# A change to a kernel

A Trainium2 kernel in Tile. Each change is traced through the code before it is run; then its result is given, and at the end why.

## The inputs

From the reference program:

~~~python
D_MODEL = 1024
BATCH = 1
SEQ = 512
DEPTH = 1
RET_HEADS = 4
RET_QK_DIM = 128
RET_V_DIM = 256
RET_CHUNK = 128
RET_QK_WIDTH = RET_HEADS * RET_QK_DIM
RET_V_WIDTH = RET_HEADS * RET_V_DIM
ROPE_BASE = 10000.0
SGU_GROUPS = 4
SGU_GROUP_DIM = 256
SGU_CHUNK = 128
SGU_WIDTH = SGU_GROUPS * SGU_GROUP_DIM
IN_WIDTHS = (RET_QK_WIDTH, RET_QK_WIDTH, RET_V_WIDTH, RET_V_WIDTH, SGU_WIDTH, SGU_WIDTH, D_MODEL, D_MODEL)
IN_WIDTH = 7168
IN_SPLITS = (512, 1024, 2048, 3072, 4096, 5120, 6144)
PEER_HEADS = 8
PEER_N_KEYS = 128
PEER_N_EXPERTS = PEER_N_KEYS * PEER_N_KEYS
PEER_KEY_DIM = 256
PEER_HALF = PEER_KEY_DIM // 2
PEER_TOPK = 16
PEER_TOKEN_BLOCK = 128
N_MOD = 6
EPS = 1e-6
kernel_name = "hybrid_retention_sgu_peer_block"
_first_inputs = setup_inputs
_narrow_inputs = setup_inputs
~~~

The reference program's inputs, by name, type and shape:

~~~text
x: float32 [1, 512, 1024]
c: float32 [1, 1024]
w_ada: float32 [1, 1024, 6144]
b_ada: float32 [1, 6144]
norm1_g: float32 [1, 1024]
w_in: float32 [1, 1024, 7168]
ret_gn_g: float32 [1, 1024]
sgu_ln_g: float32 [1, 1024]
sgu_ln_b: float32 [1, 1024]
sgu_w: float32 [1, 4, 128, 128]
sgu_b: float32 [1, 4, 128]
w_ret_out: float32 [1, 1024, 1024]
w_sgu_out: float32 [1, 1024, 1024]
w_out: float32 [1, 1024, 1024]
norm2_g: float32 [1, 1024]
peer_w_q: float32 [1, 1024, 2048]
peer_sub_keys: float32 [1, 8, 2, 128, 128]
peer_u: float32 [1, 16384, 1024]
peer_v: float32 [1, 16384, 1024]
final_g: float32 [1024]
~~~

## The kernel

This version passes the check below. Parts that the changes do not touch are left out, as marked.

~~~python
from contextlib import ExitStack
import numpy as np
import concourse.bass as bass
import concourse.tile as tile
from concourse import mybir
from concourse._compat import with_exitstack
from concourse.masks import make_identity
F32 = mybir.dt.float32
F32R = mybir.dt.float32r
F16 = mybir.dt.float16
BF16 = mybir.dt.bfloat16
I32 = mybir.dt.int32
U32 = mybir.dt.uint32
AF = mybir.ActivationFunctionType
OP = mybir.AluOpType
AX = mybir.AxisListType
S, D = 512, 1024
NT = S // 128
ND = D // 128
H = 4
# ... lines 21 to 28 stand in the diff
TB = 32
TO = 16
GSC = 2.0 ** 14
GPU = 0.75
LA = 2
PRE = 4
RAMP = 0.5
class Stream:
    def __init__(self, nc, pool):
        self.nc, self.pool, self.units = nc, pool, []
        self.ra, self.sa = 5, 3
        self.nd = self.ns = self.ng = 0
        self.raw, self.hl = {}, {}
    def add(self, ap, prep=None):
        self.units.append((ap, prep))
    def dma(self, upto):
        while self.nd < min(upto, len(self.units)):
            t = self.pool.tile([128, 1024], F32, name="raw", tag="raw", bufs=5)
# ... lines 47 to 54 left out
    def split(self, upto):
        while self.ns < min(upto, len(self.units)):
# ... lines 57 to 60 left out
            h = self.pool.tile([128, 1024], F32R, name="wh", tag="wh", bufs=4)
            l = self.pool.tile([128, 1024], F32R, name="wl", tag="wl", bufs=4)
            self.nc.scalar.copy(h, r)
# ... lines 64 to 66 left out
            self.hl[k] = (h, l)
            self.ns += 1
    def get(self):
        k = self.ng
        self.ng += 1
        self.dma(k + self.ra)
        self.split(k + self.sa)
        self.split(k + 1)
        return self.hl.pop(k)
def plan():
    steps, bq, dq, pend = [], [], [], []
    t = {"P": 0.0, "V": 0.0, "n": 0, "credit": 0.0, "go": False}
    def ahead():
        while pend and pend[0][0] <= t["P"]:
            _, st, c = pend.pop(0)
            steps.append(st)
# ... lines 83 to 89 stand in the diff
    def pump():
        while (bq or dq) and t["V"] <= t["P"] + 6.0:
            if t["credit"] >= 1.0:
                t["credit"] -= 1.0
                steps.append(("gather",))
                t["V"] += 1.3
                continue
            st, c, after = (bq or dq).pop(0)
            while len(pend) > 1:
                steps.append(pend[0][1])
                t["P"] = max(t["P"], pend[0][0]) + pend[0][2]
                pend.pop(0)
            steps.append(st)
            if st[0] == "gstart":
                t["go"] = True
            t["V"] = max(t["V"], t["P"] - 2.0) + c
            if after is not None:
                pend.append((t["V"] + 1.0, after[0], after[1]))
    def score(hp):
        steps.append(("score", hp))
        t["P"] += 0.9
        dq.append((("st1", hp), 3.2, None))
        if hp % 2:
            dq.append((("st2", hp // 2), 3.4, None))
        if hp % 4 == 3:
            bq.append((("bst1", hp // 4), 4.2, None))
            bq.append((("bst2", hp // 4), 2.4, None))
    ahead()
    ahead()
    steps.append(("chainB",))
    ahead()
    for g in range(4):
        for u in range(4):
            if g and u:
                score(4 * (g - 1) + u)
            steps.append(("q", g, u))
            t["P"] += 5.2
            t["V"] += 1.15
            if g and not u:
                score(4 * (g - 1))
            pump()
    for u in range(4):
        score(12 + u)
    bq.append((("blist", 0), 4.0, None))
    bq.append((("blist", 1), 3.4, None))
    bq.append((("blist", 2), 4.2, None))
    bq.append((("gstart",), 0.0, None))
# ... lines 137 to 143 stand in the diff
    while bq or dq:
        pump()
        if bq or dq:
            ahead()
    while pend:
        ahead()
    for _ in range(t["n"] % 2):
        ahead()
    return steps, t["n"]
@with_exitstack
def block_kernel(ctx: ExitStack, tc: tile.TileContext, a, out, dbg=None):
    nc = tc.nc
    V, A, P, T = nc.vector, nc.scalar, nc.gpsimd, nc.tensor
    def pool(name, bufs=1, side=None, space=None):
        kw = {} if space is None else {"space": space}
        return tc.tile_pool(name=name, bufs=bufs, side=side, reuse_waits="tile", **kw) if space is None \
            else tc.tile_pool(name=name, bufs=bufs, **kw)
    def dump(name, ap, slot=None):
        if dbg is not None and name in dbg:
            nc.sync.dma_start(dbg[name] if slot is None else dbg[name][slot], ap)
    psum = ctx.enter_context(pool("psum", bufs=8, space=bass.MemoryType.PSUM))
    cp = ctx.enter_context(pool("cp"))
    dr = ctx.enter_context(pool("dr", space=bass.MemoryType.DRAM))
# ... lines 167 to 174 left out
    def rsqrt(p, dst, src, n, mul, tag):
# ... lines 176 to 178 left out
        A.activation(w, src, AF.Sqrt, scale=mul, bias=epsb)
        V.tensor_scalar(m, src, mul, EPS, op0=OP.mult, op1=OP.add)
# ... lines 181 to 186 left out
        V.tensor_scalar(w, w, -0.5, 1.5, op0=OP.mult, op1=OP.add)
        V.tensor_tensor(dst, w, r, op=OP.mult)
    wt = ctx.enter_context(pool("wt"))
    big_p = ctx.enter_context(pool("big"))
    tmp2 = ctx.enter_context(pool("tmp2"))
    tmp_cm = pool("tmp"); tmp = tmp_cm.__enter__()
    def big(shape, dt, name):
        return big_p.tile(shape, dt, name=name, tag="big", bufs=6)
# ... lines 195 to 205 left out
    def ada_dma(k, where=None, eng=None):
        ada_raw[k] = []
        for h in range(2):
            t = where[:, h] if where is not None else tmp.tile([128, 4, 256], F32, name="ada", tag="ada", bufs=4)
            (eng or P).dma_start(t, a["w_ada"][k, h])
            ada_raw[k].append(t)
    def ada_acc(k):
        acc = [tmp.tile([128, 256], F32, name="acc%d" % h, tag="acc", bufs=4) for h in range(2)]
        raw = ada_raw.pop(k)
        for j in range(4):
            for h in range(2):
                kc = 4 * h + j
                if j == 0:
                    A.activation(acc[h], raw[h][:, j, :], AF.Copy, scale=cT[:, kc:kc + 1])
                else:
                    V.scalar_tensor_tensor(acc[h], raw[h][:, j, :], cT[:, kc:kc + 1], acc[h], op0=OP.mult, op1=OP.add)
        V.tensor_tensor(acc[0], acc[0], acc[1], op=OP.add)
        return acc[0]
    mod = cp.tile([128, 4, 8], F32, name="mod")
    def ada_sum(acc, which, d, gcol):
        ps = bank()
        for s in range(2):
            T.matmul(ps[:, s:s + 1], acc[:, s * 128:(s + 1) * 128], ones[:, 0:1], start=True, stop=True)
        b = mod[:, 2 * which:2 * which + 2, d]
        V.tensor_tensor(b, ps[:, 0:2], cols[:, gcol + 1:gcol + 3, d], op=OP.add)
        V.tensor_scalar(mod[:, 2 * which + 1, d:d + 1], mod[:, 2 * which + 1, d:d + 1], 1.0, cols[:, gcol, d:d + 1],
                        op0=OP.add, op1=OP.mult)
    gates = cp.tile([128, 2, D], F32, name="gates")
    def gate_sum(acc, which, q):
        ps = bank()
        T.matmul(ps[:, 0:256], ones, acc, start=True, stop=True)
        g = gates[:, which, q * 256:(q + 1) * 256]
        V.tensor_tensor(g, ps[:, 0:256], g, op=OP.add)
    GQ, GK, GV, GG, GU, GSV, GA, GB = 0, 1, 2, 4, 6, 8, 10, 12
    ws = Stream(nc, wt)
    def add_group(w, g):
        for u in range(4):
            ws.add(w[g, u])
    def add_two(w, prep=None):
        for u in range(4):
            for g in range(2):
                ws.add(w[g, u], None if prep is None else (lambda r, g=g: prep(r, g)))
# ... lines 248 to 257 left out
    def gate_prep(r, g):
        V.tensor_tensor(r.rearrange("p (a n) -> p a n", a=2), r.rearrange("p (a n) -> p a n", a=2),
                        gates[:, 0:1, g * 512:(g + 1) * 512].to_broadcast([128, 2, 512]), op=OP.mult)
    add_two(a["w_out"], gate_prep)
    steps, NAH = plan()
    NCH = 128
    items = []
    ia, jf = 0, NAH
    while ia < NAH or jf < NCH:
        if jf < NCH and (jf < NAH + PRE or (jf - NAH - PRE) * (NAH - 6) < ia * (NCH - NAH - PRE)):
            items.append((jf, True))
            jf += 1
        else:
            items.append((ia, False))
            ia += 1
    for st in steps:
        if st[0] == "U":
            ws.add(a["uT"][st[1]])
        elif st[0] == "q":
            ws.add(a["w_q"][st[1], st[2]])
    for i in range(PRE):
        ws.add(a["uT"][items[i][0]])
    for i in range(NCH):
        if PRE <= i + LA < NCH and items[i + LA][1]:
            ws.add(a["uT"][items[i + LA][0]])
        ws.add(a["v"][items[i][0] * 128:(items[i][0] + 1) * 128, :])
    def unit_mm(mode, u, wH, wL, sH, sL, targets, dds=(0, 1)):
        wH = wH.rearrange("p (a n) -> p a n", a=2)
        wL = wL.rearrange("p (a n) -> p a n", a=2)
        for ps, b in targets:
            ab = slice(b * 128, (b + 1) * 128)
            for dd in dds:
                d = 2 * u + dd
                st, sp = (d == 0), (d == 7)
                if mode == "nat":
                    T.matmul(ps, sH[:, d, ab], wH[:, dd, :], start=st, stop=False)
                    T.matmul(ps, sH[:, d, ab], wL[:, dd, :], start=False, stop=False)
                    T.matmul(ps, sL[:, d, ab], wH[:, dd, :], start=False, stop=sp)
                else:
                    T.matmul(ps, wH[:, dd, ab], sH[:, d, :], start=st, stop=False)
                    T.matmul(ps, wH[:, dd, ab], sL[:, d, :], start=False, stop=False)
                    T.matmul(ps, wL[:, dd, ab], sH[:, d, :], start=False, stop=sp)
# ... lines 300 to 308 left out
        for ps, b in banks:
            evict(b, ps)
    xn = big([128, NT, D], F32, "xn")
    stage = [big([128, 2, 2, 4, 256], F32, "stage") for _ in range(3)]
# ... lines 313 to 327 left out
    for t in range(NT):
        scr = tmp2.tile([128, D], BF16, name="scr4", tag="t2", bufs=5)
        A.activation(scr, xn[:, t, :], AF.Square, accum_out=ss[:, t:t + 1])
    rsqrt(cp, rs, ss, NT, 1.0 / D, "rq")
# ... lines 332 to 336 left out
    hH = big([128, ND, S], F32R, "hH")
    hL = big([128, ND, S], F32R, "hL")
# ... lines 339 to 341 left out
    def xT(d):
        ps = bank()
        for t in range(NT):
            T.transpose(ps[:, t * 128:(t + 1) * 128], xn[:, t, d * 128:(d + 1) * 128], ident)
        return ps
    def to_hT(d, ps):
        w = tmp2.tile([128, S], F32, name="ht", tag="t2", bufs=5)
        A.activation(w, ps, AF.Identity, bias=mod[:, 0, d:d + 1], scale=mod[:, 1, d:d + 1])
        A.copy(hH[:, d, :], w)
        V.tensor_tensor(hL[:, d, :], w, hH[:, d, :].bitcast(F32), op=OP.subtract)
    def ev_sv(g):
        def f(b, ps):
            A.activation(svg[:, b, g * 512:(g + 1) * 512], ps, AF.Gelu)
        return f
    warm = bank()
    def warm_up(n):
        for _ in range(n):
            T.matmul(warm[:, 0:128], ones, ident, start=True, stop=True)
# ... lines 360 to 362 left out
    def st_a(d):
        if d < ND:
            accd[d] = ada_acc(d) if d else acc0
    def st_b(d):
        if d < ND:
            ada_sum(accd.pop(d), 0, d, 0)
            pss[d] = xT(d)
    def st_c(d):
        if d < ND:
# ... lines 372 to 379 left out
    for d in range(ND):
# ... lines 381 to 397 left out
    lnr = big([128, 2, D], F32, "lnr")
    svg = big([128, NT, D], F32, "svg")
    nc.sync.dma_start(lnr[:, 0, :], a["ln_g"].to_broadcast([128, D]))
    nc.sync.dma_start(lnr[:, 1, :], a["ln_b"].to_broadcast([128, D]))
    nc.sync.dma_start(rope, a["rope"])
    nc.sync.dma_start(wsT, a["wsT"])
    nc.sync.dma_start(bsb, a["sgu_b"].to_broadcast([128, 512]).rearrange("p (g t) -> p g t", g=4))
    nc.sync.dma_start(gates[:, 0, :], a["b_ada"][2:3, :].to_broadcast([128, D]))
    nc.sync.dma_start(gates[:, 1, :], a["b_ada"][5:6, :].to_broadcast([128, D]))
    ws.dma(12)
    for g in range(4):
        P.affine_select(wsT[:, g, :], wsT[:, g, :], pattern=[[1, 128]], compare_op=OP.is_ge, fill=0.0,
# ... lines 410 to 415 left out
    for ps, b in banks0:
        ev_sv(0)(b, ps)
    for ps, b in banks1:
# ... lines 419 to 421 left out
    def ada_bg():
        if ada_wait:
            k, acc = ada_wait.pop()
            if k < 12:
                gate_sum(acc, 0, k - 8)
            elif k < 20:
                ada_sum(acc, 1, k - 12, 3)
            else:
                gate_sum(acc, 1, k - 20)
# ... lines 431 to 434 left out
        ada_wait.append((k, ada_acc(k)))
# ... lines 436 to 441 left out
    def ln_stats():
        for t in range(NT):
            st = tmp.tile([128, 2, 6], F32, name="st", tag="st", bufs=2)
            for i in range(2):
                V.bn_stats(st[:, i, :], svg[:, t, i * 512:(i + 1) * 512])
            V.bn_aggr(mv[:, t, :], st)
        rsqrt(cp, lrs, mv[:, :, 1], NT, 1.0, "rq")
    def ln_apply(t):
        v = svg[:, t, :]
        V.scalar_tensor_tensor(v, v, mv[:, t, 0:1], lnr[:, 0, :], op0=OP.subtract, op1=OP.mult)
        V.scalar_tensor_tensor(v, v, lrs[:, t:t + 1], lnr[:, 1, :], op0=OP.mult, op1=OP.add)
    qk = big([128, 2, H, S], F32, "qk")
    def ev_rope(w):
        def f(b, ps):
            x = ps.rearrange("p (h d) -> p h d", h=H)
            x1, x2 = x[:, :, 0:64], x[:, :, 64:128]
            cb = rope[:, b, 0:1, :].to_broadcast([128, H, 64])
            sb = rope[:, b, 1:2, :].to_broadcast([128, H, 64])
            r = tmp2.tile([128, H, 128], F32, name="rr", tag="t2", bufs=5)
            u = tmp.tile([128, H, 64], F32, name="ru", tag="ru", bufs=2)
# ... lines 462 to 464 left out
            u = tmp.tile([128, H, 64], F32, name="ru", tag="ru", bufs=2)
            V.tensor_tensor(r[:, :, 64:128], x1, sb, op=OP.mult)
            V.tensor_tensor(u, x2, cb, op=OP.mult)
            V.tensor_tensor(r[:, :, 64:128], r[:, :, 64:128], u, op=OP.add)
            pend.append((w, b, r))
        return f
    pend = []
    def rope_tr():
        w, b, r = pend.pop(0)
        ps = bank()
        for h in range(H):
            T.transpose(ps[:, h * 128:(h + 1) * 128], r[:, h, :], ident)
        A.copy(qk[:, w, :, b * 128:(b + 1) * 128], ps.rearrange("p (h t) -> p h t", h=H))
    yH = yL = None
    mixed = {}
    def mix(cc):
        g = cc // 2
        ps = bank()
        for t in range(NT):
            T.matmul(ps[:, t * 128:(t + 1) * 128], svg[:, t, cc * 128:(cc + 1) * 128], wsT[:, g, :],
                     start=True, stop=True)
        m = tmp2.tile([128, NT, 128], F32, name="mx", tag="t2", bufs=5)
        V.tensor_tensor(m, ps.rearrange("p (n t) -> p n t", n=NT), bsb[:, g:g + 1, :].to_broadcast([128, NT, 128]),
                        op=OP.add)
        mixed[cc] = m
    def split_y(cc):
        m = mixed.pop(cc).rearrange("p n t -> p (n t)")
        A.copy(yH[:, cc, :], m)
        V.tensor_tensor(yL[:, cc, :], m, yH[:, cc, :].bitcast(F32), op=OP.subtract)
    def ev_u(g):
        def f(b, ps):
            cc = 4 * g + b
            u = tmp2.tile([128, S], F32, name="ug", tag="t2", bufs=5)
            A.activation(u, ps, AF.Gelu)
# ... lines 499 to 508 left out
    yH = big([128, ND, S], F32R, "yH")
    yL = big([128, ND, S], F32R, "yL")
# ... lines 511 to 519 left out
    brb = big([128, ND, S], F32, "brb")
# ... lines 521 to 535 left out
    def dec_load(h):
        dec[h] = tmp.tile([128, S], F32, name="dec", tag="dec", bufs=2)
        P.dma_start(dec[h], a["decay"][h])
    def scores(h):
        p = tmp.tile([128, 1024], F32, name="PT", tag="ada", bufs=4)
        p2 = tmp.tile([128, 256], F32, name="PT2", tag="pt2", bufs=3)
        PT[h] = [p[:, 0:512], p[:, 512:896], p2, p[:, 896:1024]]
        for j in range(NT):
            n = (NT - j) * 128
            ps = bank()
            T.matmul(ps[:, :n], qk[:, 1, h, j * 128:(j + 1) * 128], qk[:, 0, h, j * 128:S], start=True, stop=True)
# ... lines 547 to 551 left out
    v = big([128, NT, D], F32, "v")
    def ev_v(g):
        def f(b, ps):
            A.copy(v[:, b, g * 512:(g + 1) * 512], ps)
        return f
    z = big([128, NT, D], F32, "z")
    hmv = cp.tile([128, NT, H, 2], F32, name="hmv")
    hrs = cp.tile([128, NT, H], F32, name="hrs")
    def pv(i, hp):
        ps = bank()
        for hh in range(2):
            h = 2 * hp + hh
            for j in range(i + 1):
                T.matmul(ps[:, hh * 256:(hh + 1) * 256], PT[h][j][:, (i - j) * 128:(i - j + 1) * 128],
                         v[:, j, h * 256:(h + 1) * 256], start=(j == 0), stop=(j == i))
        A.copy(z[:, i, hp * 512:(hp + 1) * 512], ps)
        for hh in range(2):
            st = tmp.tile([128, 2, 6], F32, name="st", tag="st", bufs=2)
            V.bn_stats(st[:, 0, :], ps[:, hh * 256:(hh + 1) * 256])
            V.bn_aggr(hmv[:, i, 2 * hp + hh, :], st[:, 0, :])
# ... lines 572 to 584 left out
    def ev_g(g):
        def f(b, ps):
            s_ = tmp2.tile([128, 512], F32, name="sg", tag="t2", bufs=5)
# ... lines 588 to 591 left out
    def zT(cc):
        ps = bank()
        for t in range(NT):
            T.transpose(ps[:, t * 128:(t + 1) * 128], z[:, t, cc * 128:(cc + 1) * 128], ident)
# ... lines 596 to 607 left out
    zH = big([128, ND, S], F32R, "zH")
    zL = big([128, ND, S], F32R, "zL")
    sga = None
    def ev_ga(g):
        def f(b, ps):
            nonlocal sga
            if sga is None:
                sga = big([128, ND, S], F32, "sga")
# ... lines 616 to 621 left out
    mH = big([128, ND, S], F32R, "mH")
    mL = big([128, ND, S], F32R, "mL")
    def ev_ret(g):
        def f(b, ps):
            dm = 4 * g + b
            w = tmp2.tile([128, S], F32, name="mg", tag="t2", bufs=5)
            V.tensor_tensor(w, ps, sga[:, dm, :], op=OP.mult)
            V.tensor_tensor(w, w, brb[:, dm, :], op=OP.add)
            A.copy(mH[:, dm, :], w)
# ... lines 631 to 635 left out
    dump("gates", gates)
    dump("mod", mod)
    tmp_cm.__exit__(None, None, None)
    kp = ctx.enter_context(pool("kp", side="right"))
    tk_cm = pool("tk", side="right"); tkp = tk_cm.__enter__()
    x2 = big([128, NT, D], F32, "x2")
    xn2 = big([128, NT, D], F32, "xn2")
    x2d = dr.tile([NT, 128, D], F32, name="x2d")
    for t in range(NT):
        P.dma_start(x2[:, t, :], a["x"][t * 128:(t + 1) * 128, :])
    ss2 = kp.tile([128, NT], F32, name="ss2")
    rs2 = kp.tile([128, NT], F32, name="rs2")
    bk = [[bank() for _ in range(4)] for _ in range(2)]
    last = []
    for u in range(4):
        for g in range(2):
# ... lines 652 to 656 left out
            else:
                last.append((u, g, w))
    def x2_mm(t):
        for u, g, w in last:
            unit_mm("nat", u, w[0], w[1], mH, mL, [(bk[g][t], t)])
    def x2_tile(t):
        for g in range(2):
            xx = x2[:, t, g * 512:(g + 1) * 512]
            V.tensor_tensor(xx, bk[g][t], xx, op=OP.add)
        P.dma_start(x2d[t], x2[:, t, :])
        A.activation(xn2[:, t, :], x2[:, t, :], AF.Square, accum_out=ss2[:, t:t + 1])
    def xn2_tile(t):
        rsqrt(kp, rs2[:, t:t + 1], ss2[:, t:t + 1], 1, 1.0 / D, "r2")
        V.tensor_scalar(xn2[:, t, 0:512], x2[:, t, 0:512], rs2[:, t:t + 1], None, op0=OP.mult)
        A.activation(xn2[:, t, 512:1024], x2[:, t, 512:1024], AF.Copy, scale=rs2[:, t:t + 1])
# ... lines 672 to 677 stand in the diff
        for q in range(2):
            ps = bank()
            pq.append(ps)
            for i in range(4):
                d = 4 * q + i
                T.transpose(ps[:, i * 128:(i + 1) * 128], xn2[:, t, d * 128:(d + 1) * 128], ident)
        for q in range(2):
            for i in range(4):
                d = 4 * q + i
                pi = pq[q][:, i * 128:(i + 1) * 128]
                if q:
                    V.tensor_scalar(w[:, d, :], pi, mod[:, 3, d:d + 1], mod[:, 2, d:d + 1], op0=OP.mult, op1=OP.add)
                else:
                    A.activation(w[:, d, :], pi, AF.Identity, bias=mod[:, 2, d:d + 1], scale=mod[:, 3, d:d + 1])
    def h2_split(t):
        ts = slice(t * 128, (t + 1) * 128)
        w = x2[:, t, :].rearrange("p (d t) -> p d t", d=ND)
        for q in range(2):
# ... lines 696 to 707 stand in the diff
    for t in range(NA):
        x2_mm(t + 1)
        if t < NA - 1:
            x2_tile(t + 1)
            h2_tile(t)
            xn2_tile(t + 1)
            h2_split(t)
        else:
            ws.split(ws.ng + 1)
            h2_tile(t)
            h2_split(t)
            ws.split(ws.ng + 2)
            x2_tile(t + 1)
            xn2_tile(t + 1)
    ws.sa = 3
    def chain_b():
        h2_tile(NA)
        h2_split(NA)
    sd = dr.tile([NAH // 2, 128, 2, TA], F32, name="sd")
    sp_t = [None]
    def u_mm(parts=((0, TA),)):
        h, l = ws.get()
        h = h.rearrange("p (d k) -> p d k", d=ND)
        l = l.rearrange("p (d k) -> p d k", d=ND)
# ... lines 732 to 743 stand in the diff
        if c % 2 == 1:
            P.dma_start(sd[c // 2], sp_t[0])
    keysT, qp = None, None
    MV = tkp.tile([128, NT, NHP, K], F32, name="MV")
    MI = tkp.tile([128, NT, NHP, K], U32, name="MI")
    CT = tkp.tile([128, NT, PH, K], F32, name="CT")
    CI = tkp.tile([128, NT, PH, K], U32, name="CI")
    s_b = None
    def top16(sets):
        for v_, i_, x, wk in sets:
            V.max(v_[:, 0:8], x)
# ... lines 755 to 762 left out
    def stage1(sets):
        top16([(MV[:, t, hp, :], MI[:, t, hp, :], x, tkp.tile([128, 128], F32, name="wk", tag="wk", bufs=4))
               for t, hp, x in sets])
    def stage2(sets):
        r = []
        for t, h in sets:
            c = tkp.tile([128, CAND], F32, name="cand", tag="cand", bufs=3)
            wk = tkp.tile([128, CAND], F32, name="cwk", tag="cwk", bufs=3)
            s1, s2 = MV[:, t, 2 * h, :], MV[:, t, 2 * h + 1, :]
            V.tensor_scalar(c[:, 0:16], s2, s1[:, 0:1], None, op0=OP.add)
            V.tensor_tensor(c[:, 16:72].rearrange("p (r c) -> p r c", c=8),
                            s1[:, 1:8].rearrange("p (r o) -> p r o", o=1).to_broadcast([128, 7, 8]),
                            s2[:, 0:8].rearrange("p (o c) -> p o c", o=1).to_broadcast([128, 7, 8]), op=OP.add)
            V.tensor_scalar(c[:, 72:CAND], s1[:, 8:16], s2[:, 0:1], None, op0=OP.add)
            r.append((CT[:, t, h, :], CI[:, t, h, :], c, wk))
        top16(r)
    qn, qs, s_a = [0], {}, {}
    def q_unit(g, u):
        nonlocal qbanks
# ... lines 782 to 784 left out
        unit_mm("tr", u, w[0], w[1], h2H, h2L, qbanks)
        if u == 3:
            for ps, b in qbanks:
                q = qp[:, (qn[0] % 4) * 512:(qn[0] % 4 + 1) * 512]
                qn[0] += 1
                A.copy(q, ps)
                qs[4 * g + b] = q
    qbanks = None
    def score(hp):
        q = qs.pop(hp)
        ps = bank()
# ... lines 796 to 811 stand in the diff
        n = len(tiles)
        t0 = tiles[0]
        w = n * NJ
        ii = qp[:, 0:w].bitcast(I32)
        pf, fi, u = (qp[:, i * st:i * st + w] for i in range(1, 4))
        ib = qp[:, 4 * st:4 * st + w].bitcast(BF16).rearrange("p (h w j) -> p h w j", w=2, j=K)
        sm = qp[:, 5 * st:5 * st + n * PH]
        def v3(x):
            return x.rearrange("p (h j) -> p h j", j=K)
        x = CT[:, t0:t0 + n].rearrange("p t h j -> p (t h) j")
        gv = v3(g)
        A.copy(pf, CI[:, t0:t0 + n].rearrange("p t h j -> p (t h j)"))
        V.tensor_tensor(gv, x, x[:, :, 0:1].to_broadcast([128, n * PH, K]), op=OP.subtract)
        A.activation(g, g, AF.Exp)
        V.tensor_scalar(ii, pf, 8.0, 8.0, op0=OP.max, op1=OP.subtract)
        V.tensor_scalar(ii, ii, 3, None, op0=OP.arith_shift_right)
        V.tensor_copy(fi, ii)
        V.tensor_scalar(u, fi, 1.0, 8.0, op0=OP.min, op1=OP.mult)
        V.scalar_tensor_tensor(pf, fi, -8.0, pf, op0=OP.mult, op1=OP.add)
        V.tensor_reduce(sm, gv, axis=AX.X, op=OP.add)
        V.tensor_tensor(pf, pf, u, op=OP.subtract)
        V.reciprocal(sm, sm)
        V.scalar_tensor_tensor(u, fi, 8.0, pf, op0=OP.is_ge, op1=OP.mult)
        V.tensor_tensor(ib[:, :, 0, :], v3(fi), v3(u), op=OP.add)
        V.tensor_tensor(ib[:, :, 1, :], v3(pf), v3(u), op=OP.subtract)
        V.tensor_tensor(gv, gv, sm.rearrange("p (h o) -> p h o", o=1).to_broadcast([128, n * PH, K]), op=OP.mult)
        return ib.rearrange("p h w j -> p (h w j)")
    def resolve_a(t, ib, lt):
        e = lt[:, 0:2048].bitcast(BF16).rearrange("p (i q) -> p i q", i=K)
        mx = lt[:, 2048:4096].bitcast(BF16)
        A.copy(mx.rearrange("p (i q j) -> p i q j", i=K, j=K),
               MI[:, t].rearrange("p q (i o) -> p i q o", o=1).to_broadcast([128, K, NHP, K]))
        for i in range(K):
            V.tensor_scalar(e[:, i, :], ib, float(i), None, op0=OP.is_equal)
    def resolve_b(lt, k1, k2):
        e = lt[:, 0:2048].bitcast(BF16).rearrange("p (i q) -> p i q", i=K)
        mx = lt[:, 2048:4096].bitcast(BF16)
        ef = e.rearrange("p i q -> p (i q)")
        V.tensor_tensor(ef, ef, mx, op=OP.mult)
        n = 2 * NJ * K // 2
        while n > 2 * NJ:
            V.tensor_tensor(ef[:, 0:n], ef[:, 0:n], ef[:, n:2 * n], op=OP.add)
            n //= 2
        ev = e.rearrange("p i (h w j) -> p i h w j", w=2, j=K)
        for w, dst in ((0, k1), (1, k2)):
            V.tensor_tensor(dst.rearrange("p (h j) -> p h j", h=PH), ev[:, 0, :, w, :], ev[:, 1, :, w, :], op=OP.add)
    gA = ibA = None
    kk = {}
    def soft():
        nonlocal gA, ibA
        gA = qp[:, 2624:2624 + NA * NJ]
        ibA = prep(range(NA), gA, 512)
    def lists(t, part):
        if part == 0:
            resolve_a(t, ibA[:, t * 2 * NJ:(t + 1) * 2 * NJ], lt)
            return
# ... lines 868 to 873 stand in the diff
    def lists_t(t):
# ... lines 875 to 881 stand in the diff
        gl = qp[:, o + 192:o + 256].bitcast(F16)
# ... lines 883 to 892 stand in the diff
        kf = keysT.rearrange("p a n -> p (a n)")
        if part == 0:
            ibB = prep([NA], gB, 128)
            return
        if part == 1:
            resolve_a(NA, ibB, kf)
            return
        k1, k2 = qp[:, 768:896], qp[:, 896:1024]
        resolve_b(kf, k1, k2)
        V.scalar_tensor_tensor(k1, k1, 128.0, k2, op0=OP.mult, op1=OP.add)
        V.tensor_copy(E_IDX, k1)
    NB = TA // TB
    wd = dr.tile([32, 128, NB, 4, TB], F32, name="wd")
    OH, stg = {}, {}
    ohA = ohB = None
    def w_setup():
        nonlocal ohB, IX, KX, K2, GX
        ohB = big([128, 8192], F16, "ohB")
        IX = ohB[:, 4096:6144].rearrange("p (a n) -> p a n", a=32)
        KX = ohB[:, 6144:6144 + 4 * TA].rearrange("p (t f) -> p t f", f=4)
        K2 = ohB[:, 7680:7680 + TA]
        GX = kp.tile([128, 2, TA, 4], F16, name="GX")
        P.iota(IX.rearrange("p a (t f) -> p a t f", f=4), pattern=[[4, 32], [0, TO], [1, 4]], base=0,
               channel_multiplier=0, allow_small_or_imprecise_dtypes=True)
    IX = KX = K2 = None
    K2X = {}
    def k2_wide(b):
        if b < TA // TO:
            K2X[b] = wx.tile([128, TO, 128], F16, name="k2x", tag="k2x", bufs=2)
            A.copy(K2X[b], K2[:, b * TO:(b + 1) * TO].rearrange("p (t o) -> p t o", o=1).to_broadcast([128, TO, 128]))
    def onehots(b):
        ts = slice(b * TO, (b + 1) * TO)
        def bc(x):
            return x.rearrange("p (o t) f -> p o (t f)", o=1).to_broadcast([128, 32, TO * 4])
# ... lines 927 to 931 left out
        V.tensor_tensor(Al, bc(KX[:, ts, :]), IX, op=OP.is_equal)
        V.tensor_tensor(B_, K2X.pop(b), IN.rearrange("p (o n) -> p o n", o=1).to_broadcast([128, TO, 128]),
                        op=OP.is_equal)
        V.tensor_tensor(Ah, Al, bc(GX[:, 0, ts, :]), op=OP.mult)
        V.tensor_tensor(Al, Al, bc(GX[:, 1, ts, :]), op=OP.mult)
        OH[b] = [B_] + [x.rearrange("p a (t f) -> p a t f", f=4) for x in (Ah, Al)]
    def wmm(b):
# ... lines 939 to 942 left out
        for q in range(TO // 4):
            ps = bank()
            for i in range(4):
                t = 4 * q + i
                o = ps[:, i * 128:(i + 1) * 128]
                T.matmul(o, B_[:, t, :], Ah[:, :, t, :], start=True, stop=False)
                T.matmul(o, B_[:, t, :], Al[:, :, t, :], start=False, stop=True)
            A.activation(stg[s][:, :, r + 4 * q:r + 4 * q + 4].rearrange("p k t -> p t k"),
                         ps.rearrange("p (t k) -> p t k", t=4), AF.Copy, scale=1.0 / GSC)
        if r + TO == TB:
# ... lines 953 to 982 stand in the diff
            ahead(st[1])
        elif k == "chainB":
            chain_b()
            keysT = big([128, 2 * NHP, 128], F32, "keysT")
            P.dma_start(keysT[:, :NHP, :], a["keysT"])
            s_b = keysT[:, NHP:, :]
            qp = big([128, 4096], F32, "qp")
            lt = big([128, 4096], F32, "lt")
            w_setup()
        elif k == "q":
            q_unit(st[1], st[2])
        elif k == "score":
            score(st[1])
        elif k == "st1":
            s = s_a.pop(st[1])
            stage1([(t, st[1], s[:, t, :]) for t in range(NA)])
        elif k == "st2":
            stage2([(t, st[1]) for t in range(NA)])
        elif k == "soft":
            soft()
        elif k == "list":
            lists(st[1], st[2])
        elif k == "listT":
            lists_t(st[1])
        elif k == "bst1":
            stage1([(NA, 4 * st[1] + i, s_b[:, 4 * st[1] + i, :]) for i in range(4)])
        elif k == "bst2":
            stage2([(NA, 2 * st[1]), (NA, 2 * st[1] + 1)])
        elif k == "blist":
            b_lists(st[1])
        elif k == "gstart":
            gw = big([128, 4, D], F32, "gw")
            gring = [gw[:, i, :] for i in range(4)]
            for _ in range(4):
                gather()
        elif k == "wstart":
# ... lines 1019 to 1023 left out
            gring = [wx.tile([128, D], F32, name="gw%d" % i) for i in range(3)]
            k2_wide(0)
        elif k == "oh":
            onehots(st[1])
        elif k == "gather":
            consume()
            while ng[0] - ng[1] < len(gring):
                gather()
        elif k == "wmm":
            wmm(st[1])
    dump("h2B", h2B)
    dump("wd", wd)
    while ng[1] < ng[0]:
        consume()
    wx_cm.__exit__(None, None, None)
# ... lines 1039 to 1046 stand in the diff
    nw = {False: 0, True: 0}
    def w_load(q):
        wq_t[q] = wq_r[q[0]][:, nw[q[0]] % 2]
        nw[q[0]] += 1
        nc.sync.dma_start(wq_t[q], wd[q[1]])
    def s_load(pr):
        s_t[pr] = kp.tile([128, 2, TA], F32, name="sp2", tag="spl", bufs=2)
        nc.sync.dma_start(s_t[pr], sd[pr])
# ... lines 1055 to 1086 stand in the diff
    loads = []
    seen = set()
    for i, (c, f) in enumerate(items):
        for key, fn in (() if f else ((("s", c // 2), lambda c=c: s_load(c // 2)),)) + \
                ((("w", f, c // 4), lambda c=c, f=f: w_load((f, c // 4))),):
            if key not in seen:
                seen.add(key)
                loads.append((i, fn))
    lp = [0]
    def load_upto(i):
        while lp[0] < len(loads) and loads[lp[0]][0] <= i:
            loads[lp[0]][1]()
            lp[0] += 1
    def do_u(i):
        if i < NCH and items[i][1]:
            ps = u_mm()
            g = mn.tile([128, TA], F32, name="gs", tag="gs", bufs=PRE)
            A.activation(g, ps[:, :TA], AF.Gelu)
            gs_t[items[i][0]] = g
    x3 = fo = None
    ss3 = mn.tile([128, NT], F32, name="ss3")
    ss4 = mn.tile([128, 1], F32, name="ss4")
    rs3 = mn.tile([128, NT], F32, name="rs3")
    def fin_load():
        nonlocal x3, fo
        x3 = big([128, NT, D], F32, "x3")
        fo = big([128, NT, D], F32, "fo")
        P.dma_start(x3[:, NA, :], x2d[NA])
        P.dma_start(fo[:, NA, :], a["final_g"].to_broadcast([128, D]))
    HV = [slice(0, 512), slice(512, 1024)]
# ... lines 1117 to 1122 stand in the diff
            V.tensor_tensor(w[e], accs[2 * t + e], gates[:, 1, HV[e]], op=OP.mult)
        for e in range(2):
            V.tensor_tensor(x3[:, t, HV[e]], x3[:, t, HV[e]], w[e], op=OP.add)
        sq(t, slice(0, D), ss3[:, t:t + 1])
        V.tensor_tensor(fo[:, t, :], x3[:, t, :], fo[:, NA, :], op=OP.mult)
    def fin(t):
        rsqrt(mn, rs3[:, t:t + 1], ss3[:, t:t + 1], 1, 1.0 / D, "r3")
        A.activation(fo[:, t, :], fo[:, t, :], AF.Copy, scale=rs3[:, t:t + 1])
        nc.sync.dma_start(out[t * 128:(t + 1) * 128, :], fo[:, t, :])
    def res_half(t, e):
        w = tmp2.tile([128, 512], F32, name="fw", tag="t2", bufs=5)
        V.tensor_tensor(w, accs[2 * t + e], gates[:, 1, HV[e]], op=OP.mult)
        V.tensor_tensor(x3[:, t, HV[e]], x3[:, t, HV[e]], w, op=OP.add)
        sq(t, HV[e], ss3[:, t:t + 1] if e == 0 else ss4)
    def fin_half(t):
        for e in range(2):
            V.tensor_tensor(fo[:, t, HV[e]], x3[:, t, HV[e]], fo[:, NA, HV[e]], op=OP.mult)
        V.tensor_tensor(ss4, ss4, ss3[:, t:t + 1], op=OP.add)
        rsqrt(mn, rs3[:, t:t + 1], ss4, 1, 1.0 / D, "r3")
        ts = slice(t * 128, (t + 1) * 128)
        V.tensor_scalar(fo[:, t, HV[0]], fo[:, t, HV[0]], rs3[:, t:t + 1], None, op0=OP.mult)
        A.activation(fo[:, t, HV[1]], fo[:, t, HV[1]], AF.Copy, scale=rs3[:, t:t + 1])
        for e in range(2):
            nc.sync.dma_start(out[ts, HV[e]], fo[:, t, HV[e]])
    def fin_b(k):
        x, w = x3[:, NA, :] if k else None, fo[:, 0, :] if k else None
        if k == 0:
            fin_load()
        elif k == 3:
            A.activation(dummy, ones[:, 0:1], AF.Sqrt)
            P.tensor_tensor(w, accB, gates[:, 1, :], op=OP.mult)
            P.tensor_tensor(x, x, w, op=OP.add)
        elif k == 5:
            sq(NA, slice(0, D), ss3[:, NA:NT])
        elif k == 6:
            rsqrt(mn, rs3[:, NA:NT], ss3[:, NA:NT], 1, 1.0 / D, "r3")
        elif k == 7:
            A.activation(x, x, AF.Copy, scale=rs3[:, NA:NT])
            P.tensor_tensor(x, x, fo[:, NA, :], op=OP.mult)
            P.dma_start(out[NA * 128:, :], x)
    for i in range(PRE):
        do_u(i)
    load_upto(LA + 1)
    accs = [bank("acc%d" % i) for i in range(6)]
    gathers(0)
    for i in range(LA):
# ... lines 1169 to 1175 stand in the diff
    assert not any(f for _, f in items[-LAST - LA:])
    for i in range(NCH - LAST):
        if i == NCH - LAST - 1:
            ws.sa = 4
        if i + LA >= PRE:
            do_u(i + LA)
        v_mm(i, range(NA), ws.get(), at.pop(items[i][0]))
        load_upto(i + LA + 2)
# ... lines 1184 to 1190 stand in the diff
    for i in range(NCH - LAST, NCH):
        fin_l.append((i, ws.get(), at.pop(items[i][0])))
        if i == NCH - LAST:
            for t in range(NA):
                nc.sync.dma_start(x3[:, t, :], x2d[t])
        load_upto(i + LA + 2)
        if i + LA < NCH:
# ... lines 1198 to 1209 stand in the diff
        res_half(NA - 1, e)
    fin_half(NA - 1)
def _constants():
    half = 64
    inv = (10000.0 ** (-(np.arange(half, dtype=np.float64) * 2.0 / 128))).astype(np.float32)
    ang = (np.arange(S, dtype=np.float32)[:, None] * inv[None, :]).astype(np.float32).astype(np.float64)
    rope = np.stack([np.cos(ang), np.sin(ang)], 1).astype(np.float32)
    rope = rope.reshape(NT, 128, 2, half).transpose(1, 0, 2, 3)
    lg = np.log(1.0 - 2.0 ** (-5.0 - np.arange(H, dtype=np.float64)))
    x = np.arange(S)[None, :] - np.arange(128)[:, None]
    decay = np.where(x[None] >= 0, np.exp(lg[:, None, None] * np.maximum(x, 0)[None]), 0.0) * 128.0 ** -0.5
    return np.ascontiguousarray(rope), np.ascontiguousarray(decay.astype(np.float32))
def layout(i):
# ... lines 1223 to 1226 left out
    def col(v):
        return v.reshape(8, 128).T
# ... lines 1229 to 1259 left out
def kernel(**inputs):
# ... lines 1261 to 1266 left out
    out = nc.dram_tensor("out_0_dram", (S, D), F32, kind="ExternalOutput").ap()
# ... lines 1268 to 1270 left out
    return r.results[0]["out_0_dram"].reshape(1, S, D)
~~~

## The check

Each version is built for the chip and then run in the instruction-level simulator with its race detector on. The run must end, and the outputs must be finite and agree with the reference within bounds. A version can fail by a data race, a semaphore race, a deadlock, NaN or inf, wrong values, a read of memory that it has not written, or a refusal by the build. The simulator fills memory that was never written with NaN and refuses most reads of bytes that still belong to an earlier tile. Tile gives a tile its slot at its first write; tiles of one tag take their slots in the order in which the code first writes them, while other ready work may be reordered; a deadlock over slots is found when the kernel is built.

## Change 1, to the kernel above

~~~diff
--- before.py
+++ after.py
@@ -21,8 +21,10 @@
 PH = 8
 NHP = 2 * PH
 K = 16
-TA = 384
-NA = TA // 128
+NA = 3
+TP = 128 * NA
+HC = 64
+TA = TP - HC
 EPS = 1e-6
 CAND = 16 + 7 * 8 + 8
 NEG = -3.0e38
@@ -83,7 +85,7 @@
             t["P"] += c
         steps.append(("U", t["n"]))
         t["n"] += 1
-        t["P"] += 4.05
+        t["P"] += 3.5
         t["V"] += 1.15
         if t["go"]:
             t["credit"] += GPU
@@ -137,7 +139,7 @@
     dq.append((("soft",), 4.0, None))
     for i in range(NA):
         dq.append((("list", i, 0), 3.4, None))
-        dq.append((("list", i, 1), 4.2, (("listT", i), 0.8)))
+        dq.append((("list", i, 1), 4.2 if i else 4.8, (("listT", i), 0.8)))
     dq.append((("wstart",), 0.0, None))
     for b in range(TA // TO):
         dq.append((("oh", b), 4.6, (("wmm", b), 1.8)))
@@ -672,6 +674,7 @@
     h2H = big([128, ND, S], F32R, "h2H")
     h2L = big([128, ND, S], F32R, "h2L")
     h2B = kp.tile([128, D], F32, name="h2B")
+    h2d = dr.tile([HC, D], F32, name="h2d")
     def h2_tile(t):
         w = x2[:, t, :].rearrange("p (d t) -> p d t", d=ND)
         pq = []
@@ -696,12 +699,17 @@
             dq = slice(4 * q, 4 * q + 4)
             A.copy(h2H[:, dq, ts], w[:, dq, :])
             V.tensor_tensor(h2L[:, dq, ts], w[:, dq, :], h2H[:, dq, ts].bitcast(F32), op=OP.subtract)
-        if t == NA:
+        if t in (0, NA):
             for q in range(2):
                 ps = bank()
                 for i in range(4):
                     T.transpose(ps[:, i * 128:(i + 1) * 128], w[:, 4 * q + i, :], ident)
-                A.copy(h2B[:, q * 512:(q + 1) * 512], ps)
+                if t:
+                    A.copy(h2B[:, q * 512:(q + 1) * 512], ps)
+                else:
+                    hc = tmp2.tile([128, 512], F32, name="hc", tag="t2", bufs=5)
+                    A.copy(hc[:HC, :], ps[:HC, :])
+                    P.dma_start(h2d[:, q * 512:(q + 1) * 512], hc[:HC, :])
     x2_mm(0)
     x2_tile(0)
     xn2_tile(0)
@@ -732,12 +740,13 @@
         ps = bank()
         for p, q in parts:
             for d in range(ND):
-                T.matmul(ps[:, p:q], h[:, d, :], h2H[:, d, p:q], start=(d == 0), stop=False)
-                T.matmul(ps[:, p:q], h[:, d, :], h2L[:, d, p:q], start=False, stop=False)
-                T.matmul(ps[:, p:q], l[:, d, :], h2H[:, d, p:q], start=False, stop=(d == ND - 1))
+                cs = slice(HC + p, HC + q)
+                T.matmul(ps[:, p:q], h[:, d, :], h2H[:, d, cs], start=(d == 0), stop=False)
+                T.matmul(ps[:, p:q], h[:, d, :], h2L[:, d, cs], start=False, stop=False)
+                T.matmul(ps[:, p:q], l[:, d, :], h2H[:, d, cs], start=False, stop=(d == ND - 1))
         return ps
     def ahead(c):
-        ps = u_mm(((0, 256), (256, TA)) if c == 0 else ((0, TA),))
+        ps = u_mm(((0, 192), (192, TA)) if c == 0 else ((0, TA),))
         if c % 2 == 0:
             sp_t[0] = kp.tile([128, 2, TA], F32, name="spl", tag="spl", bufs=2)
         A.activation(sp_t[0][:, c % 2, :], ps[:, :TA], AF.Gelu)
@@ -796,16 +805,19 @@
         for t in range(NT):
             T.matmul(ps[:, t * 128:(t + 1) * 128], q[:, t * 128:(t + 1) * 128], keysT[:, hp, :], start=True, stop=True)
         i = hp % 15
-        s = (qp[:, 2048 + i * TA:2048 + (i + 1) * TA] if i < 5 else lt[:, (i - 5) * TA:(i - 4) * TA])
+        s = (qp[:, 2048 + i * TP:2048 + (i + 1) * TP] if i < 5 else lt[:, (i - 5) * TP:(i - 4) * TP])
         s = s.rearrange("p (t n) -> p t n", t=NA)
-        A.copy(s, ps[:, :TA].rearrange("p (t n) -> p t n", t=NA))
-        A.copy(s_b[:, hp, :], ps[:, TA:S])
+        A.copy(s, ps[:, :TP].rearrange("p (t n) -> p t n", t=NA))
+        A.copy(s_b[:, hp, :], ps[:, TP:S])
         s_a[hp] = s
     NJ = PH * K
     IN = kp.tile([128, 128], F16, name="IN")
     P.iota(IN, pattern=[[1, 128]], base=0, channel_multiplier=0, allow_small_or_imprecise_dtypes=True)
     E_IDX = kp.tile([128, NJ], U32, name="eidx")
     gB = kp.tile([128, NJ], F32, name="gB")
+    HJ = NJ // 2
+    EC_IDX = kp.tile([128, HJ], U32, name="ecidx")
+    gC = kp.tile([128, HJ], F32, name="gC")
     GX = None
     lt = None
     def prep(tiles, g, st):
@@ -868,6 +880,15 @@
         o = 3072 + (t % 2) * 256
         kk[t] = (qp[:, o:o + 128], qp[:, o + 128:o + 256])
         resolve_b(lt, *kk[t])
+        if t == 0:
+            kc = lt[:HC, 0:NJ]
+            ec = lt[:HC, NJ:2 * NJ].bitcast(U32)
+            V.scalar_tensor_tensor(kc, kk[t][0][:HC], 128.0, kk[t][1][:HC], op0=OP.mult, op1=OP.add)
+            V.tensor_copy(ec, kc)
+            A.copy(EC_IDX[:HC, :], ec[:, :HJ])
+            P.dma_start(EC_IDX[HC:, :], ec[:, HJ:])
+            A.copy(gC[:HC, :], gA[:HC, 0:HJ])
+            P.dma_start(gC[HC:, :], gA[:HC, HJ:NJ])
         dump("k1", kk[t][0], t)
         dump("k2", kk[t][1], t)
         dump("g", gA[:, t * NJ:(t + 1) * NJ], t)
@@ -875,7 +896,9 @@
         ps = bank()
         for i, w in enumerate(kk.pop(t) + (gA[:, t * NJ:(t + 1) * NJ],)):
             T.transpose(ps[:, i * 128:(i + 1) * 128], w, ident)
-        ts = slice(t * 128, (t + 1) * 128)
+        f = 0 if t else HC
+        n = 128 - f
+        ts = slice(t * 128 + f - HC, (t + 1) * 128 - HC)
         o = 3584 + (t % 2) * 256
         gt = qp[:, o:o + 128]
         gh = qp[:, o + 128:o + 192].bitcast(F16)
@@ -883,10 +906,12 @@
         A.activation(gt, ps[:, 256:384], AF.Copy, scale=GSC)
         A.copy(gh, gt)
         P.tensor_tensor(gl, gt, gh, op=OP.subtract)
-        A.copy(KX[:, ts, :], ps[:, 0:128].rearrange("p (t o) -> p t o", o=1).to_broadcast([128, 128, 4]))
-        A.copy(K2[:, ts], ps[:, 128:256])
-        A.copy(GX[:, 0, ts, :], gh.rearrange("p (t o) -> p t o", o=1).to_broadcast([128, 128, 4]))
-        A.copy(GX[:, 1, ts, :], gl.rearrange("p (t o) -> p t o", o=1).to_broadcast([128, 128, 4]))
+        def wide(x):
+            return x[:, f:128].rearrange("p (t o) -> p t o", o=1).to_broadcast([128, n, 4])
+        A.copy(KX[:, ts, :], wide(ps[:, 0:128]))
+        A.copy(K2[:, ts], ps[:, 128 + f:256])
+        A.copy(GX[:, 0, ts, :], wide(gh))
+        A.copy(GX[:, 1, ts, :], wide(gl))
     ibB = None
     def b_lists(part):
         nonlocal ibB
@@ -953,30 +978,38 @@
             P.dma_start(wd[:, :, s].rearrange("q k f t -> k q f t"), stg.pop(s).rearrange("p (q f) t -> p q f t", f=4))
     wx = None
     dots = kp.tile([128, NJ], F32, name="dots")
+    dotC = kp.tile([128, HJ], F32, name="dotC")
+    NGT = 2 * NJ + 2 * HJ
+    def seg(i):
+        if i < 2 * NJ:
+            return ("u", "v")[i // NJ], i % NJ, E_IDX, (h2B, dots, gB, accB, NJ)
+        i -= 2 * NJ
+        return ("u", "v")[i // HJ], i % HJ, EC_IDX, (h2C, dotC, gC, accC, HJ)
+    accB = accC = h2C = None
     gt_t, gring, ng, gi = {}, [], [0, 0], [0]
     def gather():
         i = ng[0]
         ng[0] += 1
-        if i >= 2 * NJ:
+        if i >= NGT:
             return
         r = gring[gi[0] % len(gring)]
         gi[0] += 1
-        j = i % NJ
-        P.indirect_dma_start(out=r, out_offset=None, in_=a["u"] if i < NJ else a["v"],
-                             in_offset=bass.IndirectOffsetOnAxis(ap=E_IDX[:, j:j + 1], axis=0))
+        tab, j, ix, _ = seg(i)
+        P.indirect_dma_start(out=r, out_offset=None, in_=a[tab],
+                             in_offset=bass.IndirectOffsetOnAxis(ap=ix[:, j:j + 1], axis=0))
         gt_t[i] = r
     def consume():
         i = ng[1]
         ng[1] += 1
         r = gt_t.pop(i)
-        j = i % NJ
-        if i < NJ:
-            V.scalar_tensor_tensor(r, r, 1.0, h2B, op0=OP.mult, op1=OP.mult, accum_out=dots[:, j:j + 1])
-            if j == NJ - 1:
-                A.activation(cB, dots, AF.Gelu)
-                V.tensor_tensor(cB, cB, gB, op=OP.mult)
+        tab, j, _, (hx, dt, gx, acc, nj) = seg(i)
+        if tab == "u":
+            V.scalar_tensor_tensor(r, r, 1.0, hx, op0=OP.mult, op1=OP.mult, accum_out=dt[:, j:j + 1])
+            if j == nj - 1:
+                A.activation(dt, dt, AF.Gelu)
+                V.tensor_tensor(dt, dt, gx, op=OP.mult)
         else:
-            V.scalar_tensor_tensor(accB, r, cB[:, j:j + 1], accB, op0=OP.mult, op1=OP.add)
+            V.scalar_tensor_tensor(acc, r, dt[:, j:j + 1], acc, op0=OP.mult, op1=OP.add)
     for st in steps:
         k = st[0]
         if k == "U":
@@ -1039,8 +1072,10 @@
     mn = ctx.enter_context(pool("mn"))
     wq_f = [big([128, 4096], F32, "wqb") for _ in range(2)]
     wq_r = {f: wq_f[f][:, :8 * TA].rearrange("p (r b f t) -> p r b f t", r=2, b=NB, f=4) for f in (False, True)}
-    accB = wq_f[0][:, 8 * TA:8 * TA + D]
-    cB = mn.tile([128, NJ], F32, name="cB")
+    accB, accC = (wq_f[f][:, 8 * TA:8 * TA + D] for f in (False, True))
+    h2C = mn.tile([128, D], F32, name="h2C")
+    for f in (0, HC):
+        nc.sync.dma_start(h2C[f:f + HC, :], h2d)
     gr = [big([128, 4, D], F32, "gr") for _ in range(2)]
     NG = 8
     wq_t, s_t, gs_t, at = {}, {}, {}, {}
@@ -1055,32 +1090,41 @@
     def a_make(c, isfull, between=None):
         g = gs_t.pop(c) if isfull else s_t[c // 2][:, c % 2, :]
         w = mn.tile([128, TA], F32, name="aw", tag="aw", bufs=2)
-        h = mn.tile([128, TA], F32R, name="ah", tag="ah", bufs=4)
-        l = mn.tile([128, TA], F32R, name="al", tag="al", bufs=4)
+        hl = mn.tile([128, 2 * TA + HC], F32R, name="ah", tag="ah", bufs=4)
+        h, l = hl[:, 0:TA], hl[:, TA + HC:]
         V.tensor_tensor(w.rearrange("p (b t) -> p b t", t=TB), g.rearrange("p (b t) -> p b t", t=TB),
                         wq_t[isfull, c // 4][:, :, c % 4, :], op=OP.mult)
         A.copy(h, w)
+        A.copy(hl[:, TA:TA + HC], w[:, 0:HC])
         if between is not None:
             between()
         V.tensor_tensor(l, w, h.bitcast(F32), op=OP.subtract)
-        at[c] = (h, l)
+        at[c] = hl
     accs = None
     def v_mm(i, tiles, vhl, hl, halves=(0, 1)):
-        (h, l), (vh, vl) = hl, vhl
+        vh, vl = vhl
         st, sp = (i == 0), (i == NCH - 1)
         for t in tiles:
-            ts = slice(t * 128, (t + 1) * 128)
-            for x, y, s0, s1 in ((h, vh, st, False), (h, vl, False, False), (l, vh, False, sp)):
+            if t == 0:
+                x = hl[:, TA:TA + 128]
+                runs = ((x, vh, st, False), (x, vl, False, sp))
+            else:
+                o = HC + (t - 1) * 128
+                h, l = hl[:, o:o + 128], hl[:, TA + HC + o:TA + HC + o + 128]
+                runs = ((h, vh, st, False), (h, vl, False, False), (l, vh, False, sp))
+            for x, y, s0, s1 in runs:
                 for e in halves:
-                    T.matmul(accs[2 * t + e], x[:, ts], y[:, e * 512:(e + 1) * 512], start=s0, stop=s1)
+                    T.matmul(accs[2 * t + e], x, y[:, e * 512:(e + 1) * 512], start=s0, stop=s1)
     V.memset(accB, 0.0)
+    V.memset(accB, 0.0)
+    V.memset(accC, 0.0)
     cap = [2.0]
     def gathers(n):
         cap[0] = min(cap[0] + RAMP, NG - 1)
-        while ng[0] < min(2 * NJ, ng[1] + int(cap[0])):
+        while ng[0] < min(NGT, ng[1] + int(cap[0])):
             gather()
         for _ in range(n):
-            if ng[1] < 2 * NJ:
+            if ng[1] < NGT:
                 consume()
                 gather()
     gring = [gr[i // 4][:, i % 4, :] for i in range(NG)]
@@ -1117,6 +1161,22 @@
     def sq(t, es, dst):
         scr = tmp2.tile([128, D], BF16, name="scr4", tag="t2", bufs=5)
         A.activation(scr[:, es], x3[:, t, es], AF.Square, accum_out=dst)
+    part = None
+    def half_b():
+        nonlocal part
+        part = gr[1][:, 0:2, :]
+        P.dma_start(part[:HC, 1, :], accC[HC:, :])
+    def half_a():
+        for e in range(2):
+            A.copy(part[:, 0, HV[e]], accs[e])
+        nc.sync.dma_start(part[HC:, 1, :], part[:HC, 0, :])
+        A.copy(part[:HC, 0, :], accC[:HC, :])
+    def half_res():
+        V.tensor_tensor(part[:, 0, :], part[:, 0, :], part[:, 1, :], op=OP.add)
+        V.tensor_tensor(part[:, 0, :], part[:, 0, :], gates[:, 1, :], op=OP.mult)
+        V.tensor_tensor(x3[:, 0, :], x3[:, 0, :], part[:, 0, :], op=OP.add)
+        sq(0, slice(0, D), ss3[:, 0:1])
+        V.tensor_tensor(fo[:, 0, :], x3[:, 0, :], fo[:, NA, :], op=OP.mult)
     def res(t):
         w = [tmp2.tile([128, 512], F32, name="fw", tag="t2", bufs=5) for _ in range(2)]
         for e in range(2):
@@ -1169,7 +1229,7 @@
         a_make(*items[i])
     LAST = 4
     done = 0.0
-    left = 2 * NJ - ng[1]
+    left = NGT - ng[1]
     cost = [1 + (PRE <= i + LA and items[i + LA][1]) for i in range(NCH - LAST)]
     per = left / (sum(cost) - 4)
     since = 0
@@ -1184,7 +1244,7 @@
         n = int(done + cost[i] * per) - int(done)
         done += cost[i] * per
         a_make(*items[i + LA], between=lambda: gathers(n))
-        if ng[1] == 2 * NJ:
+        if i >= NCH - LAST - 4:
             fin_b(since)
             since += 1
     fin_l = []
@@ -1198,12 +1258,18 @@
             a_make(*items[i + LA])
         fin_b(since)
         since += 1
-    assert since > 7
+    assert since > 7 and ng[1] == NGT
+    half_b()
     for t in range(NA - 1):
         for i, vhl, hl in fin_l:
             v_mm(i, (t,), vhl, hl)
+        if t == 0:
+            half_a()
+            continue
         res(t)
         fin(t)
+        half_res()
+        fin(0)
     for e in range(2):
         for i, vhl, hl in fin_l:
             v_mm(i, (NA - 1,), vhl, hl, (e,))
~~~

### Trace

1. The diff, in order.
- Constants: NA=3, TP=384, HC=64, TA=320.
- `plan`: new costs, so a different NAH.
- `h2d` DRAM [64,1024]; `h2_split(0)` takes two banks and two "t2" tiles `hc`.
- `u_mm` columns are shifted by HC; parts for c=0 are 192/128.
- `score` keeps TP strides.
- New `EC_IDX`, `gC`, `dotC`; `lists(0,1)` fills the first two.
- `lists_t`: f, n, ts.
- `seg`, `gather`, `consume`: NGT=384.
- `accC` in wq_f[1], `h2C` in mn; cB is removed.
- `a_make` makes one `hl` [128,704]; `v_mm` tile 0 makes two runs.
- Memsets, loop limits NGT, `half_b/half_a/half_res`, the `fin_b` trigger, and the tail order.

2. Sizes that follow TA. NB=10 and TA//TO=20, both exact. `wq_r` needs 2·10·4·32=2560=8·TA. accB and accC sit at 2560:3584 of 4096, outside the ring. KX is 6144:7424 and K2 is 7680:8000, apart. In `score`, qp reaches 2048+5·384=3968 and lt reaches 3840; both fit 4096. `s_b` takes ps[:,384:512], 128 columns.

3. Does the new plan break the stream or the asserts? V work left to cover is about 254 against about 136 of P work without U, and each U gains about 3.5−2.13 after `gstart`, so by this rough count NAH comes to 86 or more, made even by the last loop. Gathers in that phase number at most 0.75 per U plus four, below 128. So `consume` stays in the first segment while accB is still None. In `items`, the last full chunk is admitted once ia exceeds (NAH−6)(123−NAH)/(124−NAH), which is below NAH−6, so at least six plain items remain; the assert on the last LAST+LA=6 holds.

4. `h2_split(0)`. All eight banks are held by `bk`. Can its two `bank()` calls block? `x2_tile(0)` and `x2_tile(1)` have read bk[.][0] and bk[.][1] before it in the code, so four slots come free; `h2_tile(0)` uses two. The order has no backward wait. The transpose of w[:,d,:] gives [token, feature]; rows 0..63 go to h2d columns q·512. Both halves of h2d are written before `h2C` loads it, through tracked tiles.

5. `u_mm`. Columns 64..256 and 256..384 of h2H for c=0; 64..384 later. Two start groups share one bank, and the second `start` clears bits for the whole bank. By the Trainium skill's PSUM page this harms only an open group; the first part ends with stop at d=7 before the second begins. ahead(0) runs after tile 2 is split. N=320 fits one bank.

6. `lists(0,1)`. After `resolve_b`, lt is scratch. kc=lt[:64,0:128], ec=lt[:64,128:256]. Indices are below 16384, exact in fp32, so ScalarE's copy of U32 loses nothing. EC_IDX rows 0..63 hold entries 0..63 of tokens 0..63; rows 64..127 hold entries 64..127, moved across partitions by DMA. gC takes the matching halves of gA, already normalised by `soft`. The next `resolve_a` on lt meets a WAR with the DMA, which lies on a Tile-tracked tile.

7. `lists_t`. t=0: f=64, ts=0:64, n=64; t=1: 64:192; t=2: 192:320. `wide` takes x[:,f:128] of 128 columns, so shapes agree and columns 0..319 are all written before the `oh` that reads them.

8. `seg` by hand: i=0..127 u/B, 128..255 v/B, 256..319 u/C, 320..383 v/C. At i=319 dotC is complete, Gelu and gC are applied in place, then accC adds dt[:,j]. accB and accC are zeroed first; the second memset of accB repeats the same value before any consume that adds to accB. So accC row p plus row p+64 is the full sum for token p.

9. `a_make`: h=hl[0:320], copy of w[0:64] at 320:384, l at 384:704. Tile 0's stationary is hl[320:448], which is h(0:64) then l(0:64). Runs with vh and vl put h·v on rows 0..63 and l·v on rows 64..127, both for tokens 64..127. Tile 1: o=64, h 64:192, l 448:576. Tile 2: o=192, h 192:320, l 576:704. First run has start at i=0 and the last has stop at i=127. All of hl read is written: copy, copy, subtract.

10. Gather pacing. per=left/(sum−4), the last four costs are 1, so the count reaches `left` by about i=119 and the spare four trips absorb any rounding. `gather` past NGT returns without a slot. Outstanding is at most 7 of 8 slots. The assert ng[1]==NGT holds.

11. `fin_b` now begins at i=120: k=0..3 at 120..123, k=4..7 at 124..127, so since=8. Does `fin_load` at 120 get two "big" slots? Live are h2H, h2L, two wqb, two gr: six. The last `do_u` is for item at most 121, called at i=119, so h2H and h2L have no later reader and their slots free. At k=3 accB is finished, since its segment precedes C's 128 entries.

12. Tail. Could `part`=gr[1][:,0:2] clash with gathers? All are consumed, as asserted. `half_b`: part[:64,1]←accC[64:]. `half_a`: part[:,0]←accs[0], accs[1]; DMA part[64:,1]←part[:64,0]; then part[:64,0]←accC[:64], a tracked WAR. The sum gives rows 0..63 both halves of C, rows 64..127 l·v + h·v. Every part byte is written before `half_res`. x3[:,0] was loaded at i=124; output rows 0..127 are in token order. fin_b's use of fo[:,0] as scratch ends before half_res writes it.

13. Space. mn: h2C +4096, cB −512, hl −1024, aw −512, gs −1024: +1024. kp: spl −1024, GX −1024, three new tiles +768: −1280. The net is −256 bytes per partition, so the passing sum is not exceeded. GpSimd touches no PSUM, and the partition moves all go by DMA.

14. `ah` has 4 buffers; the tail holds items 124..127, exactly four, with no fifth `a_make`. Three items ahead span at most two s pairs and two w quads per kind, so bufs=2 and r=2 suffice at any even NAH.

15. Weighing: no fault was followed to a failure. The riskiest new access is the reuse of part[:64,0] after the cross-partition DMA, closed by Tile's tracking on gr[1]; next is the early `fin_load`, closed by the assert on the last six items. The forecast is that the check is passed.

Verdict before the run: it passes the check (chance of passing: 87 in 100).

### Result

The version passed the check.

## Why change 1 passed

A near version deadlocked:

~~~text
DeadlockException: Deadlock detected!
Tile x3_13818 (needed by I-13820, InstDMACopy from kernel.py::1158) is waiting for a slot of tag 'big' of pool 'big' (bufs=6); all of that tag's slots are held by gr_10051, gr_10052, h2H_3787, h2L_3788, wqb_10046, wqb_10047.
Tile raw_14102 (needed by I-14103, InstDMACopy from kernel.py::49) is waiting for a slot of tag 'raw' (without tag= or offset=, a tile's tag is its name) of pool 'wt' (bufs=5); all of that tag's slots are held by raw_13897, raw_13940, raw_13976, raw_14009, raw_14057.
If the tiles on a line above must be live at the same time, raise bufs= for their tag or give some of them another tag.
[cut]
~~~

From that version to this one:

~~~diff
--- before.py
+++ after.py
@@ -1245,5 +1245,5 @@
         done += cost[i] * per
         a_make(*items[i + LA], between=lambda: gathers(n))
-        if ng[1] >= 2 * NJ + 8:
+        if i >= NCH - LAST - 4:
             fin_b(since)
             since += 1
~~~

The place most easily broken is the trigger of `fin_b`. Its first call runs `fin_load`, whose `x3` and `fo` need two slots of tag `big`; all six are held by h2H, h2L, two wqb and two gr. `if i >= NCH - LAST - 4:` first fires at i=120. `assert not any(f for _, f in items[-LAST - LA:])` makes items 122 to 127 plain, so the last possible `do_u` that works is item 121, at i=119. After it nothing reads h2H or h2L, and their two slots can go to `x3` and `fo`.

The near version tested `ng[1] >= 2 * NJ + 8`, i.e. 264 of 384 consumed entries. Pacing reaches 384 only near i=119, so 264 comes earlier, with `u_mm` calls still to be issued. Its message shows `x3_13818` waiting while exactly `h2H_3787`, `h2L_3788`, both wqb and both gr hold the tag. Likely the blocked `x3` load on the Pool queue stops the later gathers, and the later work that would release h2H and the `raw` slots stalls behind it; the cut message does not print that chain. The rule is from the message and the code: a slot frees only after its tile's last accessor, and where all of a tag's slots are held, the accessor that is to free one must not be stalled behind the waiter.

On a chip. No chip run of this version is shown, and a pass in the simulator leaves that open.

The trace in hindsight. Step 11 decided it: it names the same six holders as the message and puts the last `do_u` at i=119, before `fin_load` at 120. Recounted and right: 6 plain items at the end, since=8, NGT=384, the column ranges of `hl` (320:448, 448:576, 576:704), and space at +1024 −1280 = −256 bytes. Step 3 rested on a rough estimate of NAH, and Step 15 ranked the reuse of `part` above the early `fin_load`, which the near run shows to be the sharper risk. The pass settles the plan's asserts, the `ah`, `spl` and `wq_r` rotation, space, and the two-run sum for tile 0 in the simulator.

To carry over. When a change moves the point where new tiles of a full tag are first written, find the last reader of the tiles whose slots they need, and check that the new trigger fires after it on every trip rather than after some other counter.
